# A change to a kernel

A Trainium2 kernel in Tile for eight cores. Each change is traced through the code before it is run; then its result is given, and at the end why.

## The inputs

From the reference program:

~~~python
D_MODEL = 1024
BATCH = 1
SEQ = 256
DEPTH = 2
N_Q_HEADS = 8
N_KV_HEADS = 2
GQA_GROUP = N_Q_HEADS // N_KV_HEADS
HEAD_DIM = 64
WINDOW = 128
WIN_BLOCK = 128
ROPE_THETA = 10000.0
MASK_VALUE = -1e30
HGRN_HEADS = 4
HGRN_KEY_DIM = 128
HGRN_VAL_DIM = 128
HGRN_CHUNK = 16
LOGF_MIN = -4.0
LB_FLOOR = 1e-30
N_GROUPS = 4
EXPERTS_PER_GROUP = 8
N_EXPERTS = N_GROUPS * EXPERTS_PER_GROUP
TOP_K = 2
D_EXPERT = 512
MOE_BLOCK = 128
NORM_EPS = 1e-6
ATTN_Q_W = N_Q_HEADS * HEAD_DIM
ATTN_KV_W = N_KV_HEADS * HEAD_DIM
HGRN_F_W = HGRN_HEADS * HGRN_KEY_DIM
HGRN_V_W = HGRN_HEADS * HGRN_VAL_DIM
SPLIT_SIZES = (ATTN_Q_W, ATTN_KV_W, ATTN_KV_W,
               HGRN_F_W, HGRN_F_W, HGRN_F_W, HGRN_V_W, HGRN_V_W,
               D_MODEL, D_MODEL)
IN_WIDTH = sum(SPLIT_SIZES)
kernel_name = "hybrid_swa_hgrn2_hmoe_encoder"
_drawn_inputs = setup_float32
def setup_float32(seed: int = 0) -> dict:
    key = jax.random.key(0)
    ks = jax.random.split(key, 18)
    f32 = jnp.float32
    nrm = lambda k, shape, scale: jax.random.normal(k, shape, f32) * scale
    return {
        "x": nrm(ks[0], (BATCH, SEQ, D_MODEL), 1.0),
        "attn_norm_g": 1.0 + nrm(ks[1], (DEPTH, D_MODEL), 0.02),
        "w_in": nrm(ks[2], (DEPTH, D_MODEL, IN_WIDTH), D_MODEL ** -0.5),
        "sink_logits": nrm(ks[3], (DEPTH, N_Q_HEADS), 0.5),
        "hgrn_lb_table": nrm(ks[4], (DEPTH, 2, HGRN_F_W), 0.5),
        "hgrn_norm_g": 1.0 + nrm(ks[5], (DEPTH, HGRN_V_W), 0.02),
        "w_up_attn": nrm(ks[6], (DEPTH, ATTN_Q_W, D_MODEL), ATTN_Q_W ** -0.5),
        "w_up_hgrn": nrm(ks[7], (DEPTH, HGRN_V_W, D_MODEL), HGRN_V_W ** -0.5),
        "w_out": nrm(ks[8], (DEPTH, D_MODEL, D_MODEL), D_MODEL ** -0.5),
        "ffn_norm_g": 1.0 + nrm(ks[9], (DEPTH, D_MODEL), 0.02),
        "w_router_group": nrm(ks[10], (DEPTH, D_MODEL, N_GROUPS), D_MODEL ** -0.5),
        "b_router_group": nrm(ks[11], (DEPTH, N_GROUPS), 0.01),
        "w_router_expert": nrm(ks[12], (DEPTH, N_GROUPS, D_MODEL, EXPERTS_PER_GROUP), D_MODEL ** -0.5),
        "b_router_expert": nrm(ks[13], (DEPTH, N_GROUPS, EXPERTS_PER_GROUP), 0.01),
        "w_expert_gate": nrm(ks[14], (DEPTH, N_EXPERTS, D_MODEL, D_EXPERT), D_MODEL ** -0.5),
        "w_expert_up": nrm(ks[15], (DEPTH, N_EXPERTS, D_MODEL, D_EXPERT), D_MODEL ** -0.5),
        "w_expert_down": nrm(ks[16], (DEPTH, N_EXPERTS, D_EXPERT, D_MODEL), D_EXPERT ** -0.5),
        "final_norm_g": 1.0 + nrm(ks[17], (D_MODEL,), 0.02),
    }
def setup_float32(seed=0):
    import zlib
    import numpy as np
    out = dict(_drawn_inputs(seed))
    spreads = {}
    factors = {'sink_logits': 8.0,
     'hgrn_norm_g': 3.063,
     'b_router_expert': 4.183,
     'final_norm_g': 8.206,
     'b_router_group': 2.853}
    for name, (base, spread) in spreads.items():
        noise = np.random.default_rng([zlib.crc32(name.encode()), seed]).standard_normal(out[name].shape)
        drawn = base * np.exp(spread * noise) if base else spread * noise
        out[name] = __import__('jax').numpy.asarray(drawn.astype(out[name].dtype))
    for name, factor in factors.items():
        out[name] = (out[name] * factor).astype(out[name].dtype)
    return out
def setup_inputs():
    return {k: jnp.asarray(v).astype(jnp.bfloat16) for k, v in setup_float32(0).items()}
~~~

## The kernel

This version passes the check below. Parts that the changes do not touch are left out, as marked.

~~~python
import contextlib
import numpy as np
from concourse import bass, mybir
AF = mybir.ActivationFunctionType
OP = mybir.AluOpType
AX = mybir.AxisListType
BF = mybir.dt.bfloat16
F32 = mybir.dt.float32
HF = mybir.dt.float16
U16 = mybir.dt.uint16
ALL = ("core_a", "core_b", "hbm")
GROUPS = [list(range(8))]
DEPTH = 2
CAP = 32
EPS = 1e-6
NEG = -1e30
def input_shard_spec():
    return {
        "sink_logits": (None, ALL),
        "hgrn_lb_table": (None, None, ("core_a", "core_b")),
        "hgrn_norm_g": (None, ALL),
        "w_up_attn": (None, None, ALL),
        "w_up_hgrn": (None, None, ALL),
        "w_out": (None, ALL, None),
        "w_expert_gate": (None, ALL, None, None),
        "w_expert_up": (None, ALL, None, None),
        "w_expert_down": (None, ALL, None, None),
    }
# ... lines 29 to 63 left out
def kernel(tc, ins, outs):
    nc = tc.nc
    V, S, PE, GP, SY = nc.vector, nc.scalar, nc.tensor, nc.gpsimd, nc.sync
# ... lines 67 to 69 left out
    with contextlib.ExitStack() as st:
        one = st.enter_context(tc.sbuf_pool(name="one", bufs=1))
# ... lines 72 to 75 left out
        def T(shape, dt, name):
            return one.tile(list(shape), dt, name=name)
        def L(shape, dt, name):
            return phase[0].tile(list(shape), dt, name=name)
        def PS(dt=F32):
            return psum.tile([128, 512 if dt == F32 else 1024], dt, name="ps")
        def sync_dep(later, earlier):
            tc.add_manual_dep(
                later.ins,
                earlier.ins.name,
                mybir.DependencyInfo(mybir.DependencyClass.Sync, mybir.DependencyReason.DATA),
                reason="order",
            )
        hot_ps = hot.tile([128, 512], F32, name="hot")
        def warm(n, after=None):
            for _ in range(n):
                m = PE.matmul(hot_ps[:, :], cst[:, 0:128], cst[:, 0:512], start=True, stop=True)
                if after is not None:
                    sync_dep(m, after)
        def shift(n, after):
            for _ in range(n):
                sync_dep(PE.matmul(hot_ps[0:1, 0:1], cst[0:1, 0:1], cst[0:1, 0:1], start=True, stop=True), after)
        chain = []
        def wdma(o, i, depth=4):
            d = SY.dma_start(out=o, in_=i)
            if len(chain) >= depth:
                tc.add_manual_dep(
                    d.ins,
                    chain[-depth].ins.name,
                    mybir.DependencyInfo(mybir.DependencyClass.Sync, mybir.DependencyReason.DATA),
                    reason="short weight queue",
                )
            chain.append(d)
# ... lines 109 to 116 left out
        def C(name):
            o, n = coff[name]
            return cst[:, o : o + n]
# ... lines 120 to 124 left out
        S.dma_start(out=small[0:8, :], in_=ins["attn_norm_g"][0].rearrange("(k p) -> k p", p=128))
        S.dma_start(out=small[8:12, :], in_=ins["hgrn_lb_table"].rearrange("l d p -> (l d) p"))
        S.dma_start(out=small[12:14, 64:128], in_=ins["hgrn_norm_g"][:, :])
# ... lines 128 to 153 left out
        def load_router(l):
            rg = T([128, 4, 2, 4], BF, "wrg")
            re = T([128, 4, 4, 2, 8], BF, "wre")
            wdma(
                rg[:].rearrange("p g c f -> p g (c f)"),
                ins["w_router_group"][l].rearrange("(g p c) f -> p g (c f)", g=4, c=2),
            )
            wdma(
                re[:].rearrange("p e g c f -> p (e g) (c f)"),
                ins["w_router_expert"][l].rearrange("e (g p c) f -> p (e g) (c f)", g=4, c=2),
            )
            rw.append((rg, re))
        def prep_router(l, after):
            rg, re = rw[l]
            rf = T([128, 4, 2, 36], F32, "wrf")
            sync_dep(S.copy(rf[:, :, :, 0:4], rg[:]), after)
            o = rf[:, :, :, 4:36].rearrange("p g c (e f) -> p (g c) e f", e=4)
            for e in range(4):
                sync_dep(S.copy(o[:, :, e, :], re[:, e].rearrange("p g c f -> p (g c) f")), after)
            wr.append(rf)
        def load_experts(l, kinds):
            for k in kinds:
                row = [wpool.tile([128, 4, 1024] if k == "down" else [128, 8, 512], BF, name="we") for _ in range(4)]
# ... lines 177 to 191 left out
        extras = [
            (sinkb[:], ins["sink_logits"].rearrange("l o -> o l").broadcast_to((128, 2))),
            (rows[:, 0, :], ins["attn_norm_g"][1].rearrange("(g f) -> g f", g=4)),
            (rows[:, 1:3, :], ins["ffn_norm_g"].rearrange("l (g f) -> g l f", g=4)),
            (rows[:, 3, :], ins["final_norm_g"].rearrange("(g f) -> g f", g=4)),
            (xb[:], ins["x"][0][bass.ds(pid * 32, 32), :].rearrange("t (g f) -> g t f", g=4)),
            (brow[:, :, 0:4], ins["b_router_group"][:, :].unsqueeze(0).broadcast_to((32, 2, 4))),
            (
                brow[:, :, 4:36],
                ins["b_router_expert"].rearrange("l g e -> l (g e)").unsqueeze(0).broadcast_to((32, 2, 32)),
            ),
        ]
        mhalf = T([128, 2], F32, "mhalf")
        V.memset(mhalf[:], -0.5)
        last_pow = [None]
        def rstd(src, n, cols, name, scale):
            v = L([n, cols], F32, name + "v")
            V.tensor_scalar(v[:], src, scale, EPS, OP.mult, OP.add)
            r = L([n, cols], F32, name + "r")
            last_pow[0] = GP.tensor_tensor(r[:], v[:], mhalf[0:n, 0:cols], OP.pow)
            return r
        junk = L([128, 8, 260], HF, "mya")[:].rearrange("p a b -> p (a b)")
        junk0, junk1 = junk[:, 0:1024], junk[:, 1024:2048]
        ss0 = L([128, 2], F32, "ss0")
        S.activation(junk0, xf[:, 0, :], AF.Square, accum_out=ss0[:, 0:1])
        V.scalar_tensor_tensor(junk1, xf[:, 1, :], 1.0, xf[:, 1, :], OP.mult, OP.mult, accum_out=ss0[:, 1:2])
        V.tensor_copy(identb[:], C("ident"))
        smallT = PS(BF)
        PE.transpose(smallT[:, 0:16], small[0:16, :], identb[0:16, 0:16])
        sc = T([128, 16], F32, "sc")
        V.tensor_copy(sc[:], smallT[:, 0:16])
        r0 = rstd(ss0[:], 128, 2, "n0", 1.0 / 1024)
        xn0 = L([128, 2, 1024], HF, "yrecv")
        warm(9)
        V.tensor_scalar(xn0[:, 0, :], xf[:, 0, :], r0[:, 0:1], None, OP.mult)
        V.tensor_scalar(xn0[:, 1, :], xf[:, 1, :], r0[:, 1:2], None, OP.mult)
        hT0 = L([128, 8, 256], HF, "mhT")
        for k4 in range(2):
            tp = PS(HF)
            for kk_ in range(4):
# ... lines 232 to 238 left out
            for kk_ in range(4):
                k = 4 * k4 + kk_
                if k % 2:
                    S.activation(hT0[:, k, :], tp[:, 256 * kk_ : 256 * kk_ + 256], AF.Copy, scale=sc[:, k : k + 1])
                else:
                    V.tensor_scalar(hT0[:, k, :], tp[:, 256 * kk_ : 256 * kk_ + 256], sc[:, k : k + 1], None, OP.mult)
        identf = T([128, 128], F32, "identf")
        sync_dep(GP.tensor_copy(identf[:], C("ident")), last_pow[0])
        samef = T([128, 128], F32, "samef")
        sync_dep(GP.tensor_copy(samef[:], C("same_tok")), last_pow[0])
        GP.tensor_scalar(ltm[:], C("ge"), -1.0, 1.0, OP.mult, OP.add)
        for a, n_ in enumerate(("ge", "le")):
            GP.tensor_scalar(bias_win[:, 128 * a : 128 * a + 128], C(n_), 1e30, -1e30, OP.mult, OP.add)
        ones1 = T([128, 1], F32, "ones1")
        GP.memset(ones1[:], 1.0)
        onesb = T([128, 128], HF, "onesb")
        GP.memset(onesb[:], 1.0)
        lbm = T([128, 2], F32, "lbm")
        V.tensor_tensor(lbm[:], sc[:, 8:10], sc[:, 10:12], OP.max)
        lbe = T([128, 4], F32, "lbe")
        V.tensor_tensor(lbe[:, 0:2], sc[:, 8:10], lbm[:], OP.subtract)
        V.tensor_tensor(lbe[:, 2:4], sc[:, 10:12], lbm[:], OP.subtract)
        S.activation(lbe[:], lbe[:], AF.Exp)
        lbs = T([128, 2], F32, "lbs")
        V.tensor_tensor(lbs[:], lbe[:, 0:2], lbe[:, 2:4], OP.add)
        V.reciprocal(lbs[:], lbs[:])
        lb = T([128, 2, 2], F32, "lb")
        V.memset(lb[:, 0, :], 0.0)
        V.tensor_tensor(lb[:, 1, :], lbe[:, 2:4], lbs[:], OP.mult)
        lbv = lb[:].rearrange("p a b -> p (a b)")
        fc = T([128, 4], F32, "fc")
        V.tensor_scalar(fc[:], lbv, -0.5, 0.5, OP.mult, OP.add)
        fa = T([128, 4], F32, "fa")
        V.tensor_scalar(fa[:], lbv, 1e-30, None, OP.max)
        V.tensor_tensor(fa[:], fa[:], fc[:], OP.add)
        e4 = float(np.exp(-4.0))
        fmin = T([128, 4], F32, "fmin")
        fci = T([128, 4], F32, "fci")
        V.tensor_scalar(fci[:], fc[:], 1e-30, None, OP.max)
        V.reciprocal(fci[:], fci[:])
        V.tensor_scalar(fmin[:], fa[:], -1.0, e4, OP.mult, OP.add)
        V.tensor_tensor(fmin[:], fmin[:], fci[:], OP.mult)
        ka = T([128, 4], F32, "ka")
        V.tensor_scalar(ka[:], fa[:], -0.5, 0.5, OP.mult, OP.add)
        kc = T([128, 4], F32, "kc")
        V.tensor_scalar(kc[:], fc[:], -0.5, None, OP.mult)
        gcol = T([128, 2], F32, "gcol")
        V.tensor_scalar(gcol[:], sc[:, 12:14], 0.5, None, OP.mult)
        kp = [[T([128, 4, 4, 32], BF, "kp%d%d" % (d, a)) for a in range(2)] for d in range(2)]
        for d in range(2):
            for a in range(2):
                GP.memset(kp[d][a][:], 0.0)
        at = [T([128, 2, 128], HF, "at%d" % d) for d in range(2)]
        for d in range(2):
            GP.memset(at[d][:], 0.0)
        xs = T([128, 2, 257], F32, "xs")
        GP.memset(xs[:, :, 0:1], 0.0)
        sinkf = T([128, 2], F32, "sinkf")
        gvec = T([128, 4, 256], BF, "gvec")
        gc = T([128, 2, 2, 4], F32, "gc")
        brf = T([32, 2, 36], F32, "brf")
        xr = T([128, 256], F32, "xr0")
        def late_constants(after):
            sync_dep(V.tensor_copy(xr[:], xb[:]), after)
            sync_dep(V.tensor_copy(brf[:], brow[:]), after)
            ps = PS()
            for l in range(2):
                for c in range(2):
                    o = 8 * l + 4 * c
                    PE.matmul(ps[:, o : o + 4], rows[:, 1 + l, c:256:2], identb[0:4, 0:4], start=True, stop=True)
            sync_dep(V.tensor_copy(gc[:].rearrange("p l c g -> p (l c g)"), ps[:, 0:16]), after)
            for i in range(4):
                ps = PS()
                PE.matmul(ps[:, 0:256], C("grp")[0:4, :], rows[:, i, :], start=True, stop=True)
                sync_dep(S.copy(gvec[:, i, :], ps[:, 0:256]), after)
        def norm_stat(x, name, hot_n=0):
            junk = L([128, 256], F32, "junk")
            ss = L([128, 1], F32, name + "ss")
            S.activation(junk[:], x[:], AF.Square, accum_out=ss[:])
            ps = PS()
            warm(hot_n, PE.matmul(ps[:, 0:1], samef[:], ss[:], start=True, stop=True))
            return rstd(ps[:, 0:1], 128, 1, name, 1.0 / 1024)
        def gather(dst, sends):
            with tc.collective(replica_groups=GROUPS, shared_outs=[dst], sems=1) as cc:
                (sem,) = cc.sems
                inc = 0
                for o, i, kw in sends:
                    inc += cc.remote_dma_broadcast_einops(o, i, remote_sem=sem, **kw)
                cc.wait_inc(sem, inc, acquire=[dst])
        def reduce_tokens(make, x_old, name, ys):
            yr = L([128, 2, 1024], HF, "yrecv")
            for a in range(2):
                for h in range(2):
                    o = ys[:, a, 512 * h : 512 * h + 512]
                    if h == 0:
                        sent = S.copy(o, make(a, h))
                    else:
                        V.tensor_copy(o, make(a, h))
            warm(10, sent)
            if name == "xr0":
                shift(16, sent)
            gather(yr[:], [(yr[:], ys[:], dict(rearrange="R (S p) a f -> S (R p) a f"))])
            acc = PS()
# ... lines 342 to 351 left out
            xn = T([128, 256], F32, name)
            sent = V.tensor_tensor(xn[:], acc[:, 0:256], x_old[:], OP.add)
            return xn
        def mixer(l, xr):
            tag = "m"
            w = win[l]
            if l == 0:
                def xk(k):
                    return hT0[:, k, :]
                def xt(k, a, j):
                    return hT0[:, k, 128 * a + 32 * j : 128 * a + 32 * j + 32]
            else:
                r = norm_stat(xr, tag, 4)
                hb = L([128, 256], HF, tag + "hb")
                V.scalar_tensor_tensor(hb[:], xr[:], r[:], gvec[:, 0, :], OP.mult, OP.mult)
                tp = PS(HF)
                for c in range(2):
                    PE.transpose(tp[:, 128 * c : 128 * c + 128], hb[:, 128 * c : 128 * c + 128], C("ident"))
                hs = L([128, 256], HF, tag + "hs")
                sent = V.tensor_copy(hs[:], tp[:, 0:256])
                warm(11, sent)
                shift(15, sent)
                hT = L([128, 8, 256], HF, tag + "hT")
                gather(hT[:], [(hT[:], hs[:], dict(repeat="R p f -> S p R f"))])
                hv = hT[:].rearrange("p r (c g q) -> p r c g q", c=2, g=4)
                def xk(k):
                    return hv[:, :, k % 2, k // 2, :]
                def xt(k, a, j):
                    return hv[:, 4 * a + j, k % 2, k // 2, :]
            def proj(dst, c0, n, tp=None):
                for k in range(8):
                    PE.matmul(dst, w[:, k, c0 : c0 + n], xk(k), start=(k == 0), stop=(k == 7), tile_position=tp)
            pz = PS()
            proj(pz[:, 0:256], 256, 128)
            proj(pz[:, 256:512], 384, 128)
            pq = PS()
            proj(pq[:, 0:256], 128, 128)
            pqk = PS()
            proj(pqk[:, 0:256], 0, 128)
            with tc.manual_schedule(engines={mybir.EngineType.Activation}):
                th = L([128, 2, 256], F32, tag + "th")
                S.activation(th[:].rearrange("p a b -> p (a b)"), pz[:, :], AF.Tanh, scale=0.5)
                lf = L([128, 2, 256], F32, tag + "lf")
                kk = L([128, 2, 256], HF, tag + "kk")
                for d in range(2):
                    i = 2 * l + d
                    V.tensor_scalar(th[:, d, :], th[:, d, :], fmin[:, i : i + 1], None, OP.max)
                    GP.tensor_scalar(kk[:, d, :], th[:, d, :], kc[:, i : i + 1], ka[:, i : i + 1], OP.mult, OP.add)
                for d in range(2):
                    i = 2 * l + d
                    S.activation(lf[:, d, :], th[:, d, :], AF.Ln, scale=fc[:, i : i + 1], bias=fa[:, i : i + 1])
                qc = L([128, 256], HF, tag + "qc")
                qs = L([128, 256], HF, tag + "qs")
                V.tensor_tensor(qc[:], pqk[:, 0:256], C("cos"), OP.mult)
                V.tensor_tensor(qs[:], pqk[:, 0:256], C("sin"), OP.mult)
                pr = PS()
                for i, n in enumerate(("q", "k")):
                    PE.matmul(pr[0:64, 256 * i : 256 * i + 256], C("sel_" + n), qc[:], start=True, stop=False)
                    PE.matmul(pr[0:64, 256 * i : 256 * i + 256], C("rot_" + n), qs[:], start=False, stop=True)
                pvi = PS()
                for a in range(2):
                    for k in range(8):
                        for j in range(4):
                            PE.matmul(
                                pvi[32 * j : 32 * j + 32, 128 * a : 128 * a + 128],
                                xt(k, a, j),
                                w[:, k, 512:640],
                                start=(k == 0),
                                stop=(k == 7),
                                tile_position=(0, 32 * j),
                            )
                pog = PS()
                proj(pog[64:128, 0:256], 640, 64, (0, 64))
                for d in range(2):
                    V.tensor_tensor_scan(
                        xs[:, d, 1:257], ones1[:].broadcast_to((128, 256)), lf[:, d, :], 0.0, OP.mult, OP.add
                    )
                tq = L([128, 256], F32, tag + "tq")
                S.activation(tq[:], pq[:, 0:256], AF.Tanh, scale=0.5)
                qh = L([128, 256], HF, tag + "qh")
                dd = L([128, 2, 256], F32, tag + "lf")
                ep = L([128, 2, 256], BF, tag + "ep")
                en = L([128, 2, 256], BF, tag + "en")
                du = L([128, 2, 16], F32, tag + "du")
                eu = L([128, 2, 16], F32, tag + "eu")
                for d in range(2):
                    src = xs[:, d, 1:257] if d == 0 else xs[:, d, 0:256]
                    mid = xs[:, d, 16:257].rearrange("p (i c) -> p i c", c=1)[:, ::32, :]
                    V.tensor_tensor(
                        dd[:, d, :].rearrange("p (i c) -> p i c", c=32),
                        src.rearrange("p (i c) -> p i c", c=32),
                        mid.broadcast_to((128, 8, 32)),
                        OP.subtract,
                    )
                GP.tensor_tensor(du[:], xs[:, :, 16:257:16], xs[:, :, 0:256:16], OP.subtract)
                V.scalar_tensor_tensor(qh[:], tq[:], 1.0, pq[:, 0:256], OP.add, OP.mult)
                for d in range(2):
                    S.activation(ep[:, d, :], dd[:, d, :], AF.Exp)
                    S.activation(en[:, d, :], dd[:, d, :], AF.Exp, scale=-1.0)
                S.activation(eu[:], du[:], AF.Exp)
                dx = L([128, 2, 2, 4, 4], F32, tag + "dx")
                dm = L([128, 2, 2, 4], F32, tag + "dm")
                for a in range(2):
                    b0 = 128 * a
                    mids = xs[:, 0, b0 + 16 : b0 + 128 : 32].unsqueeze(2).broadcast_to((128, 4, 4))
                    ends = xs[:, 0, b0 + 32 : b0 + 129 : 32].unsqueeze(1).broadcast_to((128, 4, 4))
                    GP.tensor_tensor(dx[:, 0, a], mids, ends, OP.subtract)
                    mids = xs[:, 1, b0 + 16 : b0 + 128 : 32].unsqueeze(2).broadcast_to((128, 4, 4))
                    beg = xs[:, 1, b0 : b0 + 128 : 32].unsqueeze(1).broadcast_to((128, 4, 4))
                    GP.tensor_tensor(dx[:, 1, a], beg, mids, OP.subtract)
                cen = xs[:, 0, 128:129].broadcast_to((128, 4))
                GP.tensor_tensor(dm[:, 0, 0], cen, xs[:, 0, 32:129:32], OP.subtract)
                GP.tensor_tensor(dm[:, 0, 1], xs[:, 0, 144:257:32], cen, OP.subtract)
                cen = xs[:, 1, 128:129].broadcast_to((128, 4))
                GP.tensor_tensor(dm[:, 1, 0], xs[:, 1, 128:256:32], cen, OP.subtract)
                GP.tensor_tensor(dm[:, 1, 1], cen, xs[:, 1, 16:128:32], OP.subtract)
                dxf = dx[:].rearrange("p d a i j -> p (d a i j)")
                V.tensor_scalar(dxf, dxf, 0.0, None, OP.min)
                ex = L([128, 2, 2, 4, 4], F32, tag + "ex")
                S.activation(ex[:].rearrange("p d a i j -> p (d a i j)"), dxf, AF.Exp)
                em = L([128, 2, 2, 4], F32, tag + "em")
                S.activation(
                    em[:].rearrange("p d a i -> p (d a i)"), dm[:].rearrange("p d a i -> p (d a i)"), AF.Exp
                )
                qk = L([64, 512], HF, tag + "qk")
# ... lines 477 to 486 left out
                    PE.matmul(
                        psc[:, 128 : 384][:, 128 * a : 128 * a + 128],
                        identb[:],
                        bias_win[:, 128 * a : 128 * a + 128],
                        start=False,
                        stop=True,
                    )
                vi = L([128, 2, 128], HF, tag + "vi")
                S.copy(vi[:].rearrange("p a b -> p (a b)"), pvi[:, 0:256])
                if l == 0:
                    S.copy(sinkf[:], sinkb[:])
                pg = PS()
                proj(pg[:, 0:256], 704, 128)
                proj(pg[:, 256:512], 832, 128)
                tog = L([128, 256], F32, tag + "tq")
                S.activation(tog[64:128, :], pog[64:128, 0:256], AF.Tanh, scale=0.5)
                sog = L([128, 256], F32, tag + "sog")
                V.scalar_tensor_tensor(sog[64:128, :], tog[64:128, :], 1.0, pog[64:128, 0:256], OP.add, OP.mult)
                mx = L([128, 2], F32, tag + "mx")
                sc3 = psc[:, :].rearrange("p (a s) -> p a s", a=2)
                V.reduce_max(mx[:], sc3, axis=AX.X)
                nm = L([128, 2], F32, tag + "nm")
                V.tensor_scalar(nm[:], mx[:], sinkf[:, l : l + 1], -1.0, OP.max, OP.mult)
                pf = L([128, 512], HF, tag + "pf")
                den = L([128, 2], F32, tag + "den")
                for a in range(2):
                    S.activation(
                        pf[:, 256 * a : 256 * a + 256],
                        sc3[:, a, :],
                        AF.Exp,
                        bias=nm[:, a : a + 1],
                        accum_out=den[:, a : a + 1],
                    )
                es = L([128, 2], F32, tag + "es")
                S.activation(es[:], nm[:], AF.Exp, bias=sinkf[:, l : l + 1])
                def c32(ap):
                    return ap.rearrange("p (i c) -> p i c", c=32)
                qm, kx, qx = [], [], []
                for d in range(2):
                    eq, ek = (ep, en) if d == 0 else (en, ep)
                    q_ = L([128, 256], BF, tag + "qm%d" % d)
                    km = L([128, 256], BF, tag + "km%d" % d)
                    V.tensor_tensor(km[:], kk[:, d, :], ek[:, d, :], OP.mult)
                    V.tensor_tensor(q_[:], qh[:], eq[:, d, :], OP.mult)
                    for a in range(2):
                        diag = kp[d][a][:].rearrange("p i j c -> p (i j) c")[:, 0:16:5, :]
                        GP.tensor_copy(diag, c32(km[:, 128 * a : 128 * a + 128]))
                    ke = L([128, 256], BF, tag + "ke%d" % d)
                    sel = eu[:, d, 1:16:2] if d == 0 else eu[:, d, 0:16:2]
                    V.tensor_tensor(c32(ke[:]), c32(km[:]), sel.unsqueeze(2).broadcast_to((128, 8, 32)), OP.mult)
                    for a in range(2):
                        for i in range(4):
                            j0, j1 = (0, i) if d == 0 else (i + 1, 4)
                            if j1 <= j0:
                                continue
                            V.tensor_tensor(
                                kp[d][a][:, i, j0:j1, :],
                                c32(ke[:, 128 * a + 32 * j0 : 128 * a + 32 * j1]),
                                ex[:, d, a, i, j0:j1].unsqueeze(2).broadcast_to((128, j1 - j0, 32)),
                                OP.mult,
                            )
                    ks, qsx = (0, 1) if d == 0 else (1, 0)
                    kx_ = L([128, 128], BF, tag + "kx%d" % d)
                    GP.tensor_tensor(
                        c32(kx_[:]),
                        c32(ke[:, 128 * ks : 128 * ks + 128]),
                        em[:, d, 0].unsqueeze(2).broadcast_to((128, 4, 32)),
                        OP.mult,
                    )
                    qx_ = L([128, 128], BF, tag + "qx%d" % d)
                    GP.tensor_tensor(
                        c32(qx_[:]),
                        c32(q_[:, 128 * qsx : 128 * qsx + 128]),
                        em[:, d, 1].unsqueeze(2).broadcast_to((128, 4, 32)),
                        OP.mult,
                    )
# ... lines 563 to 566 left out
                for d in range(2):
# ... lines 568 to 578 left out
                    PE.matmul(pa[:, 256:384], kx[d][:], qx[d][:], start=True, stop=True)
                    m = C("le" if d == 0 else "ge").bitcast(U16)
                    V.copy_predicated(
                        at[d][:], m.unsqueeze(1).broadcast_to((128, 2, 128)), pa[:, 0:256].rearrange("p (a t) -> p a t", a=2)
                    )
                    S.copy(ao[:, d, :], pa[:, 256:384])
                V.tensor_tensor(den[:], den[:], es[:], OP.add)
                V.reciprocal(den[:], den[:])
                pn = L([128, 512], HF, tag + "pn")
                for a in range(2):
                    S.activation(
                        pn[:, 256 * a : 256 * a + 256], pf[:, 256 * a : 256 * a + 256], AF.Copy, scale=den[:, a : a + 1]
                    )
                po = PS()
# ... lines 593 to 614 left out
                    )
                yp = L([128, 260], HF, tag + "yp")
                S.copy(yp[0:64, 0:256], pya[0:64, 0:256])
                V.scalar_tensor_tensor(
                    yp[64:128, 0:256], po[64:128, 0:256], gcol[64:128, l : l + 1], sog[64:128, :], OP.mult, OP.mult
                )
                pss = PS()
                for a in range(2):
                    PE.matmul(
                        pss[:, a : a + 1], o2[64:128, 128 * a : 128 * a + 128], onesb[64:128, 0:1], start=True, stop=True
                    )
                sq = yp[:, 256:260].bitcast(BF)
                V.tensor_copy(sq[:, 0:2], pss[:, 0:2])
                sent = V.tensor_tensor(sq[:, 2:4], pss[:, 0:2], sq[:, 0:2], OP.subtract)
                tg = L([128, 2, 256], F32, tag + "th")[:].rearrange("p a b -> p (a b)")
                S.activation(tg, pg[:, :], AF.Tanh, scale=0.5)
                sg = L([128, 2, 256], F32, tag + "sg")[:].rearrange("p a b -> p (a b)")
                GP.tensor_scalar(sg, tg, 0.5, 0.5, OP.mult, OP.add)
            ya = L([128, 8, 260], HF, tag + "ya")
            gather(ya[:], [(ya[:], yp[:], dict(repeat="R p f -> S p R f"))])
            if l == 0:
                late_constants(sent)
            prep_router(l, sent)
            warm(8 - l, sent)
            shift(15 * l, sent)
            ssr = L([128, 2], F32, tag + "ssr")
            V.reduce_sum(ssr[:], ya[:, :, 256:260].bitcast(BF).rearrange("p r (h a) -> p a r h", h=2), axis=AX.XY)
            rs = rstd(ssr[:], 128, 2, tag + "h", 1.0 / 512)
            pua, puh = PS(), PS()
            for r_ in range(8):
                PE.matmul(pua[:, 0:256], wup[l][0:64, r_, :], ya[0:64, r_, 0:256], start=(r_ == 0), stop=(r_ == 7))
                PE.matmul(
                    puh[:, 0:256],
# ... lines 648 to 653 left out
            for a in range(2):
                PE.matmul(
                    prs[:, 128 * a : 128 * a + 128],
                    rs[:, a : a + 1].broadcast_to((128, 128)),
                    identf[:],
                    start=True,
# ... lines 660 to 664 left out
            for a in range(2):
                def half(ap):
                    return ap.rearrange("p (s a q) -> p s a q", s=8, a=2)[:, :, a, :]
                o = mg[:, 128 * a : 128 * a + 128].rearrange("p (s q) -> p s q", s=8)
                V.tensor_tensor(half(m1[:]), half(pua[:, 0:256]), half(sg[:, 0:256]), OP.mult)
                V.tensor_tensor(half(m2[:]), half(puh[:, 0:256]), half(sg[:, 256:512]), OP.mult)
                V.tensor_tensor(half(m2[:]), half(m2[:]), half(prs[:, 0:256]), OP.mult)
                V.tensor_tensor(o, half(m1[:]), half(m2[:]), OP.add)
            def make(a, h):
                ps = PS()
                PE.matmul(
                    ps[:, :], mg[:, 128 * a : 128 * a + 128], wout[l][:, 512 * h : 512 * h + 512], start=True, stop=True
                )
                return ps[:, :]
            return reduce_tokens(make, xr, "xr1", L([128, 2, 1024], HF, "ysend"))
        def moe(l, xr):
# ... lines 681 to 685 left out
            V.tensor_tensor(
                hT[:].rearrange("p (k q) -> p k q", k=8),
                tp[:, 0:256].rearrange("p (k q) -> p k q", k=8),
                gc[:, l].rearrange("p c g -> p (c g)").unsqueeze(2).broadcast_to((128, 8, 32)),
                OP.mult,
            )
# ... lines 692 to 698 left out
            lg = L([32, 36], F32, tag + "lg")
            sent = V.scalar_tensor_tensor(lg[:], plg[0:32, 0:36], r[0:32, :], brf[:, l, :], OP.mult, OP.add)
            V.scalar_tensor_tensor(hb[:], xr[:], r[:], gvec[:, 1 + l, :], OP.mult, OP.mult)
            warm(8, sent)
            big = L([32, 4], F32, tag + "big")
            V.tensor_scalar(big[:], lg[:, 0:4], float(2.0**100), None, OP.mult)
# ... lines 705 to 707 left out
            V.scalar_tensor_tensor(
                le[:],
                big[:].unsqueeze(2).broadcast_to((32, 4, 8)),
                gm[:],
                lg[:, 4:36].rearrange("p (g e) -> p g e", g=4),
                OP.subtract,
                OP.add,
            )
            lef = le[:].rearrange("p g e -> p (g e)")
            t8 = L([32, 8], F32, tag + "t8")
            V.max(t8[:], lef)
            e2 = L([32, 1], F32, tag + "e2")
            S.activation(e2[:], t8[:, 0:1], AF.Exp, scale=-1.0, bias=t8[:, 1:2])
            ngm = L([32, 1], F32, tag + "ngm")
            V.tensor_scalar(ngm[:], gm[:], -float(2.0**-100), None, OP.mult)
            ge = L([32, 4], F32, tag + "ge")
            pt = L([32, 1], F32, tag + "pt")
            S.activation(ge[:], lg[:, 0:4], AF.Exp, bias=ngm[:], accum_out=pt[:])
            m1 = L([32, 32], F32, tag + "m1")
            V.tensor_scalar(m1[:], lef, t8[:, 0:1], None, OP.is_equal)
            den = L([32, 1], F32, tag + "den")
            V.scalar_tensor_tensor(den[:], e2[:], 1.0, pt[:], OP.add, OP.mult)
            m2 = L([32, 32], F32, tag + "m2")
            V.tensor_scalar(m2[:], lef, t8[:, 1:2], e2[:], OP.is_equal, OP.mult)
            V.reciprocal(den[:], den[:])
            V.tensor_tensor(m1[:], m1[:], m2[:], OP.add)
            r1 = L([32, 32], F32, tag + "r1")
            sent = V.tensor_scalar(r1[:], m1[:], den[:], None, OP.mult)
            warm(5, sent)
            rm = L([128, 2, 4], F32, tag + "rm")
            with tc.collective(replica_groups=GROUPS, shared_outs=[hall[:], rm[:]], sems=2) as cc:
                inc = 0
                for g in range(4):
                    inc += cc.remote_dma_broadcast_einops(
                        hall[:, :, g, :],
                        hb[32 * g : 32 * g + 32, :],
                        remote_sem=cc.sems[0],
                        repeat="R (a p) f -> S (R p) a f",
                        sizes=dict(a=2),
                    )
                inc1 = cc.remote_dma_broadcast_einops(
                    rm[:], r1[:], remote_sem=cc.sems[1], rearrange="R (a p) (S e) -> S (R p) a e", sizes=dict(a=2)
                )
                cc.wait_inc(cc.sems[0], inc, acquire=[hall[:]])
                cc.wait_inc(cc.sems[1], inc1, acquire=[rm[:]])
            mk = L([128, 2, 4], HF, tag + "mk")
            sent = V.tensor_scalar(mk[:], rm[:], 0.0, None, OP.is_gt)
            cnt = PS()
            for a in range(2):
# ... lines 757 to 764 left out
            V.scalar_tensor_tensor(
                qp[:], pps[:, 0:8], 1.0, mk[:].rearrange("p a e -> p (a e)"), OP.add, OP.mult
            )
            hall2 = hall[:].rearrange("p a g f -> p a (g f)")
# ... lines 769 to 771 left out
            ys = L([128, 2, 1024], HF, "ysend")
            GP.memset(ys[:], 0.0)
            def columns(ps, x_, ws, n, c0, fill=(0, 0, 0, 0)):
                for k in range(n):
# ... lines 776 to 786 left out
            def slots(q, n):
                oh = L([128, 2, 128], HF, "oh" + n)
                def pairs(t):
                    return t[:].rearrange("p a (e c) -> p (a e) c", e=4)
                V.tensor_tensor(
                    pairs(oh),
                    q.unsqueeze(2).broadcast_to((128, 8, CAP)),
                    C("iota1").unsqueeze(1).broadcast_to((128, 8, CAP)),
                    OP.is_equal,
                )
                ohw = L([128, 2, 128], HF, "ohw" + n)
                V.tensor_tensor(
                    pairs(ohw),
                    pairs(oh),
                    rm[:].rearrange("p a e -> p (a e)").unsqueeze(2).broadcast_to((128, 8, CAP)),
                    OP.mult,
                )
                return oh, ohw
            def pick(oh, ohw, n):
                xg = L([128, 8, 128], HF, "xg" + n)
                for k4 in range(2):
                    pg = PS()
                    for k in range(4):
                        c0 = 512 * k4 + 128 * k
                        for a in range(2):
                            PE.matmul(
                                pg[:, 128 * k : 128 * k + 128],
                                hall2[:, a, c0 : c0 + 128],
                                oh[:, a, :],
# ... lines 816 to 819 left out
                    if k4 == 0:
                        S.copy(o, pg[:, :])
                    else:
                        V.tensor_copy(o, pg[:, :])
                pw = PS(HF)
                for a in range(2):
# ... lines 826 to 829 left out
            def gate(xg, pgt):
                columns(pgt, xg, we[l, "gate"], 8, 0)
                return pgt
            def ffn(xg, pgt, fill=(0, 0, 0, 0)):
                pup = PS()
                tg = L([128, 512], F32, "etg")
                S.activation(tg[:], pgt[:, :], AF.Tanh, scale=0.5)
                sg = L([128, 512], F32, "esg")
                V.scalar_tensor_tensor(sg[:], tg[:], 1.0, pgt[:, :], OP.add, OP.mult)
                columns(pup, xg, we[l, "up"], 8, 0)
                hh = L([128, 512], HF, "ehh")
                hhT = L([128, 4, 128], HF, "ehhT")
                for f2 in range(2):
                    c = slice(256 * f2, 256 * f2 + 256)
                    V.scalar_tensor_tensor(hh[:, c], sg[:, c], 0.5, pup[:, c], OP.mult, OP.mult)
                    pt_ = PS(HF)
                    for f in range(2):
# ... lines 847 to 853 left out
                for h in range(2):
                    py = PS()
                    columns(py, hhT, we[l, "down"], 4, 512 * h, fill if h == 0 else (0, 0, 0, 0))
                    for q_ in range(2):
                        c = slice(256 * q_, 256 * q_ + 256)
                        o = yy[:, 512 * h + 256 * q_ : 512 * h + 256 * q_ + 256]
                        if q_ == 0:
                            S.copy(o, py[:, c])
                        else:
                            V.tensor_copy(o, py[:, c])
                return yy
            def give(wtT, yy, more, a, h):
                ps = PS()
                c = slice(512 * h, 512 * h + 512)
                if more is not None:
                    PE.matmul(ps[:, :], C("ident"), more[:, a, c], start=True, stop=False)
                PE.matmul(ps[:, :], wtT[:, a, :], yy[:, c], start=(more is None), stop=True)
                return ps[:, :]
# ... lines 872 to 920 left out
~~~

## The check

Each version is built for the chip and then run in the instruction-level simulator with its race detector on. The run must end, and the outputs must be finite and agree with the reference within bounds. A version can fail by a data race, a semaphore race, a deadlock, NaN or inf, wrong values, a read of memory that it has not written, or a refusal by the build. The simulator fills memory that was never written with NaN and refuses most reads of bytes that still belong to an earlier tile. Tile gives a tile its slot at its first write; tiles of one tag take their slots in the order in which the code first writes them, while other ready work may be reordered; a deadlock over slots is found when the kernel is built. The race detector takes semaphore waits and drains, with what follows from them, as order. Queue order serves between TensorE's matmuls and transposes, except in the row-tile case below; on another engine it does not order a compute instruction's write after an earlier compute instruction's read, whatever the distance. It also counts as data races, when nothing orders them, two engines on one PSUM bank and 32-partition quadrant, reads included; two matmuls from different row tiles of one tiling mode into one bank and quadrant; and two Pool instructions in which different Q7 cores both read or both write the same 16 partitions, the cores being counted from each operand's start partition. A wait on an engine's compute instruction covers its earlier compute instructions. Most reads of SBUF or PSUM bytes last written under another tensor's name are refused, padding included.

## Change 1, to the kernel above

~~~diff
--- before.py
+++ after.py
@@ -213,6 +213,7 @@
         junk = L([128, 8, 260], HF, "mya")[:].rearrange("p a b -> p (a b)")
         junk0, junk1 = junk[:, 0:1024], junk[:, 1024:2048]
         ss0 = L([128, 2], F32, "ss0")
+        S.preload_act_table_set("natural_log_exp_and_others")
         S.activation(junk0, xf[:, 0, :], AF.Square, accum_out=ss0[:, 0:1])
         V.scalar_tensor_tensor(junk1, xf[:, 1, :], 1.0, xf[:, 1, :], OP.mult, OP.mult, accum_out=ss0[:, 1:2])
         V.tensor_copy(identb[:], C("ident"))
@@ -266,24 +267,17 @@
         V.memset(lb[:, 0, :], 0.0)
         V.tensor_tensor(lb[:, 1, :], lbe[:, 2:4], lbs[:], OP.mult)
         lbv = lb[:].rearrange("p a b -> p (a b)")
-        fc = T([128, 4], F32, "fc")
-        V.tensor_scalar(fc[:], lbv, -0.5, 0.5, OP.mult, OP.add)
-        fa = T([128, 4], F32, "fa")
-        V.tensor_scalar(fa[:], lbv, 1e-30, None, OP.max)
-        V.tensor_tensor(fa[:], fa[:], fc[:], OP.add)
+        kb = T([128, 4], F32, "kb")
+        V.tensor_scalar(kb[:], lbv, -1.0, 1.0, OP.mult, OP.add)
+        kn = T([128, 4], F32, "kn")
+        V.tensor_scalar(kn[:], lbv, -1.0, None, OP.add)
         e4 = float(np.exp(-4.0))
-        fmin = T([128, 4], F32, "fmin")
-        fci = T([128, 4], F32, "fci")
-        V.tensor_scalar(fci[:], fc[:], 1e-30, None, OP.max)
-        V.reciprocal(fci[:], fci[:])
-        V.tensor_scalar(fmin[:], fa[:], -1.0, e4, OP.mult, OP.add)
-        V.tensor_tensor(fmin[:], fmin[:], fci[:], OP.mult)
-        ka = T([128, 4], F32, "ka")
-        V.tensor_scalar(ka[:], fa[:], -0.5, 0.5, OP.mult, OP.add)
-        kc = T([128, 4], F32, "kc")
-        V.tensor_scalar(kc[:], fc[:], -0.5, None, OP.mult)
+        emax = T([128, 4], F32, "emax")
+        V.tensor_scalar(emax[:], lbv, -1.0, e4, OP.mult, OP.add)
+        V.tensor_scalar(emax[:], emax[:], 1e-8, 1.0 / (1.0 - e4), OP.max, OP.mult)
+        V.reciprocal(emax[:], emax[:])
         gcol = T([128, 2], F32, "gcol")
-        V.tensor_scalar(gcol[:], sc[:, 12:14], 0.5, None, OP.mult)
+        V.tensor_copy(gcol[:], sc[:, 12:14])
         kp = [[T([128, 4, 4, 32], BF, "kp%d%d" % (d, a)) for a in range(2)] for d in range(2)]
         for d in range(2):
             for a in range(2):
@@ -369,6 +363,7 @@
                     PE.transpose(tp[:, 128 * c : 128 * c + 128], hb[:, 128 * c : 128 * c + 128], C("ident"))
                 hs = L([128, 256], HF, tag + "hs")
                 sent = V.tensor_copy(hs[:], tp[:, 0:256])
+                sync_dep(S.preload_act_table_set("natural_log_exp_and_others"), sent)
                 warm(11, sent)
                 shift(15, sent)
                 hT = L([128, 8, 256], HF, tag + "hT")
@@ -390,16 +385,21 @@
             proj(pqk[:, 0:256], 0, 128)
             with tc.manual_schedule(engines={mybir.EngineType.Activation}):
                 th = L([128, 2, 256], F32, tag + "th")
-                S.activation(th[:].rearrange("p a b -> p (a b)"), pz[:, :], AF.Tanh, scale=0.5)
+                S.activation(th[:].rearrange("p a b -> p (a b)"), pz[:, :], AF.Exp, scale=-1.0)
                 lf = L([128, 2, 256], F32, tag + "lf")
                 kk = L([128, 2, 256], HF, tag + "kk")
+                sk = L([128, 2, 256], F32, tag + "sk")
                 for d in range(2):
                     i = 2 * l + d
-                    V.tensor_scalar(th[:, d, :], th[:, d, :], fmin[:, i : i + 1], None, OP.max)
-                    GP.tensor_scalar(kk[:, d, :], th[:, d, :], kc[:, i : i + 1], ka[:, i : i + 1], OP.mult, OP.add)
+                    V.tensor_scalar(th[:, d, :], th[:, d, :], emax[:, i : i + 1], None, OP.min)
                 for d in range(2):
                     i = 2 * l + d
-                    S.activation(lf[:, d, :], th[:, d, :], AF.Ln, scale=fc[:, i : i + 1], bias=fa[:, i : i + 1])
+                    S.activation(lf[:, d, :], th[:, d, :], AF.Ln, bias=1.0)
+                    if l > 0:
+                        S.activation(th[:, d, :], th[:, d, :], AF.Ln, scale=lbv[:, i : i + 1], bias=1.0)
+                S.activation(
+                    sk[:].rearrange("p a b -> p (a b)"), lf[:].rearrange("p a b -> p (a b)"), AF.Exp, scale=-1.0
+                )
                 qc = L([128, 256], HF, tag + "qc")
                 qs = L([128, 256], HF, tag + "qs")
                 V.tensor_tensor(qc[:], pqk[:, 0:256], C("cos"), OP.mult)
@@ -423,11 +423,18 @@
                 pog = PS()
                 proj(pog[64:128, 0:256], 640, 64, (0, 64))
                 for d in range(2):
-                    V.tensor_tensor_scan(
-                        xs[:, d, 1:257], ones1[:].broadcast_to((128, 256)), lf[:, d, :], 0.0, OP.mult, OP.add
-                    )
+                    if l == 0:
+                        V.tensor_tensor_scan(
+                            xs[:, d, 1:257], ones1[:].broadcast_to((128, 256)), lf[:, d, :], 0.0, OP.mult, OP.subtract
+                        )
+                    else:
+                        V.tensor_tensor_scan(xs[:, d, 1:257], th[:, d, :], lf[:, d, :], 0.0, OP.add, OP.subtract)
                 tq = L([128, 256], F32, tag + "tq")
-                S.activation(tq[:], pq[:, 0:256], AF.Tanh, scale=0.5)
+                S.activation(tq[:], pq[:, 0:256], AF.Exp, scale=-1.0)
+                GP.tensor_scalar(tq[:], tq[:], 1.0, -1.0, OP.add, OP.pow)
+                for d in range(2):
+                    i = 2 * l + d
+                    GP.tensor_scalar(kk[:, d, :], sk[:, d, :], kn[:, i : i + 1], kb[:, i : i + 1], OP.mult, OP.add)
                 qh = L([128, 256], HF, tag + "qh")
                 dd = L([128, 2, 256], F32, tag + "lf")
                 ep = L([128, 2, 256], BF, tag + "ep")
@@ -444,7 +451,7 @@
                         OP.subtract,
                     )
                 GP.tensor_tensor(du[:], xs[:, :, 16:257:16], xs[:, :, 0:256:16], OP.subtract)
-                V.scalar_tensor_tensor(qh[:], tq[:], 1.0, pq[:, 0:256], OP.add, OP.mult)
+                V.tensor_tensor(qh[:], pq[:, 0:256], tq[:], OP.mult)
                 for d in range(2):
                     S.activation(ep[:, d, :], dd[:, d, :], AF.Exp)
                     S.activation(en[:, d, :], dd[:, d, :], AF.Exp, scale=-1.0)
@@ -499,9 +506,10 @@
                 proj(pg[:, 0:256], 704, 128)
                 proj(pg[:, 256:512], 832, 128)
                 tog = L([128, 256], F32, tag + "tq")
-                S.activation(tog[64:128, :], pog[64:128, 0:256], AF.Tanh, scale=0.5)
+                S.activation(tog[64:128, :], pog[64:128, 0:256], AF.Exp, scale=-1.0)
                 sog = L([128, 256], F32, tag + "sog")
-                V.scalar_tensor_tensor(sog[64:128, :], tog[64:128, :], 1.0, pog[64:128, 0:256], OP.add, OP.mult)
+                GP.tensor_scalar(tog[64:128, :], tog[64:128, :], 1.0, -1.0, OP.add, OP.pow)
+                V.tensor_tensor(sog[64:128, :], pog[64:128, 0:256], tog[64:128, :], OP.mult)
                 mx = L([128, 2], F32, tag + "mx")
                 sc3 = psc[:, :].rearrange("p (a s) -> p a s", a=2)
                 V.reduce_max(mx[:], sc3, axis=AX.X)
@@ -627,9 +635,9 @@
                 V.tensor_copy(sq[:, 0:2], pss[:, 0:2])
                 sent = V.tensor_tensor(sq[:, 2:4], pss[:, 0:2], sq[:, 0:2], OP.subtract)
                 tg = L([128, 2, 256], F32, tag + "th")[:].rearrange("p a b -> p (a b)")
-                S.activation(tg, pg[:, :], AF.Tanh, scale=0.5)
+                S.activation(tg, pg[:, :], AF.Exp, scale=-1.0)
                 sg = L([128, 2, 256], F32, tag + "sg")[:].rearrange("p a b -> p (a b)")
-                GP.tensor_scalar(sg, tg, 0.5, 0.5, OP.mult, OP.add)
+                GP.tensor_scalar(sg, tg, 1.0, -1.0, OP.add, OP.pow)
             ya = L([128, 8, 260], HF, tag + "ya")
             gather(ya[:], [(ya[:], yp[:], dict(repeat="R p f -> S p R f"))])
             if l == 0:
@@ -733,6 +741,7 @@
             V.tensor_tensor(m1[:], m1[:], m2[:], OP.add)
             r1 = L([32, 32], F32, tag + "r1")
             sent = V.tensor_scalar(r1[:], m1[:], den[:], None, OP.mult)
+            sync_dep(S.preload_act_table_set("exp_and_others"), sent)
             warm(5, sent)
             rm = L([128, 2, 4], F32, tag + "rm")
             with tc.collective(replica_groups=GROUPS, shared_outs=[hall[:], rm[:]], sems=2) as cc:
~~~

### Trace

1. Hunks in order.
 - Hunk 1: a preload of an activation table set on the Activation queue before the first Square. No buffer.
 - Hunk 2: `fc, fa, fmin, fci, ka, kc` go; `kb, kn, emax` come, all [128,4] F32 from `lbv`. `gcol` becomes a copy.
 - Hunk 3: a preload tied to `sent`.
 - Hunk 4: `th` becomes exp(-z), clamped by `emax`; `lf` is Ln(1+e); for l>0 `th` is rewritten in place; new tile `sk`, tag "msk".
 - Hunk 5: the scan subtracts; `tq` goes through a Pool add/pow; the `kk` writes move later, onto `sk`.
 - Hunk 6: `qh` is a plain product.
 - Hunk 7: `tog` is exp on partitions 64..127, then a new Pool op on `tog[64:128, :]`, then `sog`.
 - Hunk 8: `sg` on Pool becomes add/pow.
 - Hunk 9: a preload of `exp_and_others` in moe.

2. Is the forget-gate algebra kept? With e = exp(-z) and f = lb + (1-lb)/(1+e), f = (1+lb·e)/(1+e). `lf` holds ln(1+e). For l=0, `lb[:, 0, :]` is 0, so the scan state·1 - lf is right. For l=1, `th` becomes ln(1+lb·e) with column i = 2 or 3 of `lbv`, and the scan (th + state) - lf gives ln f summed. The clamp f >= e4 means e <= (1-e4)/(e4-lb); `emax` is the reciprocal of max(e4-lb, 1e-8)/(1-e4), which is that bound. For lb = 0 it is about 0.982/0.0183 = 53.6, and f is then 0.0183 = exp(-4). For lb above e4 it is about 9.8e7, finite. The values agree.

3. Do the scale factors of two still cancel? Before, kk = (1-f)/2 and qh = (tanh+1)·q = 2·silu(q); now kk = sk·(lb-1) + (1-lb) = 1-f with sk = 1/(1+e), and qh = silu(q). The product is equal. `sog` loses a 2 and `gcol` loses its 0.5. `sg` is 1/(1+exp(-x)) = 0.5·tanh(x/2)+0.5. All cancel.

4. Are the new names written before they are read? `kb`, `kn`, `emax` are written from `lbv` at once. `sk` is filled over all 512 columns before the two `kk` ops. `kk` is written over d=0,1 before `km` reads it. The old `fc`, `fa`, `ka`, `kc`, `fmin` have no remaining printed reader. No unwritten read appears there.

5. Can a shared tag deadlock? `dd` takes tag "mlf" after `lf`. Readers of `lf` are now the scans and the `sk` Exp; that Exp is written on Activation before anything that needs `dd`, and it needs only `lf`. `tog` takes tag "mtq" after `tq`; the readers of `tq` are the Pool pow and `qh`, and neither needs anything later on Activation than the `tq` Exp. `tg` takes "mth" after the Lns and, for l=1, the scans read `th`. Every release comes from work earlier than the claim.

6. Are the operands legal? The Pool ops read `tq`, `sk`, `tog`, `tg`, all SBUF; `pq`, `pog`, `pg` are read by Scalar and Vector only. Exponentiation on Pool is already used as `tensor_tensor` pow; whether the `tensor_scalar` form takes pow with an immediate, the Trainium skill does not say. `sk` adds 2 KiB per partition; the pool total cannot be formed from the printed lines.

7. Do PSUM accesses overlap across engines? `pq`: the Activation Exp, then Pool on `tq`, then Vector `qh`, chained by data. `pog`: the Exp, Pool, then `sog`, likewise. `pg`: one reader. These banks are ordered.

8. Which cores run the Pool op of hunk 7? `GP.tensor_scalar(tog[64:128, :], tog[64:128, :], 1.0, -1.0, OP.add, OP.pow)` starts at partition 64. Counted from the operand's start, cores 0..3 read and write partitions 64..127. Every other printed Pool op with more than 64 partitions starts at 0, so there cores 4..7 serve 64..127. The check treats different cores both reading or both writing the same 16 partitions as a race unless a semaphore wait or a drain orders the two instructions. The Trainium skill's GPSIMD page says that consecutive Pool instructions are no barrier between cores, so queue order gives nothing. Every Pool neighbour therefore needs an order with this op.

9. Earlier neighbours: `tq` pow, `kk`, `du`, `dx`, `dm`, all from partition 0. The Pool op waits on the `tog` Exp. Activation is in manual order, and the `em` Exp, which reads `dm` after Pool wrote it, stands before the `tog` Exp. A wait on an engine's compute instruction covers its earlier compute instructions, so the last `dm` op and what precedes it on Pool are covered. The same-slot pair `tq`/`tog` is covered too, through `qh`. This side closes.

10. Later neighbours: `GP.tensor_copy(diag, c32(km[...]))`, then the `kx_` and `qx_` products, twice for d=0,1. Each reads and writes 128 partitions from 0: for d=0, a=0 core 4 reads `km` on partitions 64..79, while core 0 reads `tog` on 64..79. What orders the two? The diag copy waits on Vector `km`, which waits on `kk` and on `en[:, 0, :]`. None of these depends on `tog`.

11. One bridge is the Vector queue: `sog` reads `tog` after Pool, and if `sog` stands before `km` on Vector, a wait on `km` covers it. But manual order is set for Activation alone; Vector and Pool may be reordered. Inputs of `km` for d=0 are ready after the `en` Exp, which stands on Activation before `ex`, `em`, the `vi` copy, `sinkf` and the `tog` Exp. `sog` needs the `tog` Exp and then the Pool pow. Between them Vector has `km`, `q_` and `ke` ready and nothing binding it to hold them.

12. With `km` pulled ahead, the diag copies become ready while `tog` is pending on Activation. If Pool issues diag, then the `tog` pow, the pow needs by data only the `tog` Exp; diag feeds `kp` for TensorE, which the Exp does not need, so no data dependence links them. If Pool issues the pow, then diag, diag waits on a `km` that precedes `sog`. By data unordered either way. A schedule in the written Vector order closes it. For d=1 the same holds by data for its copies and products.

13. Does the old code have this shape? There `sog` was a single Vector op from `tog` and `pog`; no Pool op began at 64. Hunk 8's op on `tg` starts at 0, as do the others, so its cores match its neighbours'.

14. The preloads: the listed set holding both exp and ln serves the mixer, and the build adds a load wherever a function lacks its set. Moe preloads the set with exp and tanh. They move no data.

15. Weighing: the arithmetic, tags and operands hold in the printed lines, apart from the unsettled `tensor_scalar` pow form. The fault met first is the Pool op on `tog[64:128, :]`, whose cores differ from those of the diag copies and of `kx_`/`qx_` on partitions 64..127, with no wait for data between them once Vector takes ready work early. It depends on the schedule, but the readiness order favours it. The forecast is a data race between Pool instructions in the first mixer.

Verdict before the run: it fails with a data race (chance of passing: 32 in 100).

### Result

The version was refused by the build.

~~~text
AssertionError: tensor_scalar on nc.gpsimd: op0=add and op1=pow must each be one of bypass, add, subtract, mult, max, min, is_equal, is_gt, is_ge, is_le, is_lt, the Pool engine's TENSOR_SCALAR op set (neuron-cc: NCC_IXCG966 "Instruction engine check failed (Pool)"; a bit-vector op pair is a Vector-engine-only form there, NCC_IBIR766). not_equal and the bit-vector ops run on nc.vector.tensor_scalar; divide, pow, mod and abs_max on neither engine's tensor_scalar
~~~

## Trying a fix

The message refuses `op0=add` with `op1=pow` in a `tensor_scalar` on `nc.gpsimd`: `add` is in the Pool set, `pow` is not, and `nc.vector.tensor_scalar` does not take it either. Step 6 left this form open. Change 1 writes the pair three times, on `tq`, `tog` and `sg`; the build stops at the first that it traces, so mending `tq` alone would meet the next. The accepted `pow` in `rstd` is a `tensor_tensor`. A repair must supply 1/(1+e) from exp(-z) with accepted operations. A Vector add followed by `V.reciprocal`, already used on `lbs` and `den`, gives exactly that. Putting both on Vector, rather than a Pool `tensor_tensor` pow, also removes the Pool instruction starting at partition 64 that step 8 distrusts, and leaves every table-set choice of the change intact.

~~~diff
--- before.py
+++ after.py
@@ -432,5 +432,6 @@
                 tq = L([128, 256], F32, tag + "tq")
                 S.activation(tq[:], pq[:, 0:256], AF.Exp, scale=-1.0)
-                GP.tensor_scalar(tq[:], tq[:], 1.0, -1.0, OP.add, OP.pow)
+                V.tensor_scalar(tq[:], tq[:], 1.0, None, OP.add)
+                V.reciprocal(tq[:], tq[:])
                 for d in range(2):
                     i = 2 * l + d
@@ -509,5 +510,6 @@
                 S.activation(tog[64:128, :], pog[64:128, 0:256], AF.Exp, scale=-1.0)
                 sog = L([128, 256], F32, tag + "sog")
-                GP.tensor_scalar(tog[64:128, :], tog[64:128, :], 1.0, -1.0, OP.add, OP.pow)
+                V.tensor_scalar(tog[64:128, :], tog[64:128, :], 1.0, None, OP.add)
+                V.reciprocal(tog[64:128, :], tog[64:128, :])
                 V.tensor_tensor(sog[64:128, :], pog[64:128, 0:256], tog[64:128, :], OP.mult)
                 mx = L([128, 2], F32, tag + "mx")
@@ -638,5 +640,6 @@
                 S.activation(tg, pg[:, :], AF.Exp, scale=-1.0)
                 sg = L([128, 2, 256], F32, tag + "sg")[:].rearrange("p a b -> p (a b)")
-                GP.tensor_scalar(sg, tg, 1.0, -1.0, OP.add, OP.pow)
+                V.tensor_scalar(sg, tg, 1.0, None, OP.add)
+                V.reciprocal(sg, sg)
             ya = L([128, 8, 260], HF, tag + "ya")
             gather(ya[:], [(ya[:], yp[:], dict(repeat="R p f -> S p R f"))])
~~~

No `tensor_scalar` carries `pow` any more, and each pair yields 1/(1+e) from SBUF operands, so the values of steps 2 and 3 stand. No tile or count is added, and no printed Pool instruction starts at partition 64. What remains open was hidden by the early refusal: room for the 2 KiB of `sk`, the later preloads, the operand order of the scans' `subtract`, and a slot deadlock through left-out lines. A pass is likelier than not. Chance of passing: 77 in 100.

The patched version passed the check.

The run confirms the cause and the three replacements together: the version builds and passes the check, though it was not run on a chip. The patch cures the fault for the check. It gives up the Pool placement of these three steps and puts two Vector instructions in each place. A `tensor_tensor` pow with a -1 exponent tile could keep them on Pool, but that form was not tried, and on `tog` it would bring back the start at partition 64.

## Why change 1 failed

The rule comes from the message: both ops of a Pool `tensor_scalar` must be in that form's own set, and being accepted in another Pool form does not put an op there. Before the change, `sg` used `OP.mult, OP.add`, which are both allowed. `tq` had no Pool op, and `sog` came from one Vector instruction that read `tog` directly.

On a chip. The build refuses this version, so no program exists and nothing reaches a chip.

The trace in hindsight. Step 6 reached the place and left the `tensor_scalar` form of pow open. Step 15 then kept that only as an unsettled point and named a schedule-dependent race as "the fault met first", which is false: a build refusal comes before any race.

The printed code gave a warning. `V.memset(mhalf[:], -0.5)` fills a tile that, in the printed lines, only supplies the exponent of the pow in `rstd`, and no printed `tensor_scalar` used `OP.pow` before the change.

Steps 8 to 12 expected a race from the Pool op starting at partition 64. The refused version never ran, and the patched version has no such op, so its pass neither confirms nor refutes that race. Step 12 only supposed `km` pulled ahead, and the forecast of step 15 then rested on Vector taking `km` before `sog`, which nothing printed establishes. Step 9 closed its side too early: it counted `kk` among what precedes the last `dm` op on Pool, but step 11 itself lets Pool be reordered, and no printed line binds the `kk` ops before the `dm` ops.

To carry over. When a change puts a new ALU op into an engine's `tensor_scalar`, check that op against that instruction form's own allowed set; `pow` passing in a Pool `tensor_tensor` does not carry over.
